# A change to a kernel

A Trainium2 kernel in Tile. Each change is traced through the code before it is run; then its result is given, and at the end why.

## The inputs

From the reference program:

~~~python
D_MODEL = 1024
BATCH = 1
SEQ = 256
DEPTH = 2
DEC_BATCH = 8
DEC_SEQ = 8
PAST_LEN = 2048
PAGE_SIZE = 128
N_POOL_GROUPS = 4
POOL_WINDOWS = (2, 4, 8, 16)
POOL_WIDTH = D_MODEL
POOL_GROUP_DIM = POOL_WIDTH // N_POOL_GROUPS
POOL_BUF = max(POOL_WINDOWS) - 1
CONV_WIDTH = D_MODEL
CONV_KERNEL = 31
CONV_BUF = CONV_KERNEL - 1
N_MEM = 256
XATTN_HEADS = 4
XATTN_HEAD_DIM = D_MODEL // XATTN_HEADS
XATTN_WIDTH = XATTN_HEADS * XATTN_HEAD_DIM
N_BRANCHES = 3
D_FF = 2816
EPS = 1e-6
IN_COLS = POOL_WIDTH + 2 * CONV_WIDTH + XATTN_WIDTH + N_BRANCHES * D_MODEL
kernel_name = "hybrid_pool_conv_xattn_macaron_decoder_step"
_drawn_inputs = setup_inputs
def setup_inputs(seed: int = 0) -> dict:
    key = jax.random.key(seed)
    ks = jax.random.split(key, 32)
    f32 = jnp.float32
    def nrm(k, shape, scale):
        return jax.random.normal(k, shape, f32) * scale
    def gain(k, shape):
        return 1.0 + 0.05 * jax.random.normal(k, shape, f32)
    return {
        "x_prompt": nrm(ks[0], (BATCH, SEQ, D_MODEL), 1.0),
        "x_sample": nrm(ks[1], (DEC_BATCH, DEC_SEQ, D_MODEL), 1.0),
        "mem_prompt": nrm(ks[2], (BATCH, N_MEM, D_MODEL), 1.0),
        "state_pool": nrm(ks[3], (DEPTH, DEC_BATCH, POOL_BUF, POOL_WIDTH), 1.0),
        "state_conv": nrm(ks[4], (DEPTH, DEC_BATCH, CONV_BUF, CONV_WIDTH), 0.5),
        "cache_mem_k": nrm(ks[5], (DEPTH, DEC_BATCH, N_MEM, XATTN_HEADS, XATTN_HEAD_DIM), 1.0),
        "cache_mem_v": nrm(ks[6], (DEPTH, DEC_BATCH, N_MEM, XATTN_HEADS, XATTN_HEAD_DIM), 1.0),
        "ffn1_norm": gain(ks[7], (DEPTH, D_MODEL)),
        "ffn1_w_gu": nrm(ks[8], (DEPTH, D_MODEL, 2 * D_FF), D_MODEL ** -0.5),
        "ffn1_w_down": nrm(ks[9], (DEPTH, D_FF, D_MODEL), D_FF ** -0.5),
        "mix_norm": gain(ks[10], (DEPTH, D_MODEL)),
        "w_in": nrm(ks[11], (DEPTH, D_MODEL, IN_COLS), D_MODEL ** -0.5),
        "mem_norm": gain(ks[12], (DEPTH, D_MODEL)),
        "w_mem_kv": nrm(ks[13], (DEPTH, D_MODEL, 2 * XATTN_WIDTH), D_MODEL ** -0.5),
        "w_pool": nrm(ks[14], (DEPTH, N_POOL_GROUPS, POOL_GROUP_DIM, POOL_GROUP_DIM), POOL_GROUP_DIM ** -0.5),
        "pool_scale": 0.5 + 0.1 * jax.random.normal(ks[15], (DEPTH, POOL_WIDTH), f32),
        "w_dw": nrm(ks[16], (DEPTH, CONV_KERNEL, CONV_WIDTH), CONV_KERNEL ** -0.5),
        "b_dw": nrm(ks[17], (DEPTH, CONV_WIDTH), 0.02),
        "conv_ln_g": gain(ks[18], (DEPTH, CONV_WIDTH)),
        "conv_ln_b": nrm(ks[19], (DEPTH, CONV_WIDTH), 0.02),
        "w_pw": nrm(ks[20], (DEPTH, CONV_WIDTH, D_MODEL), CONV_WIDTH ** -0.5),
        "w_out": nrm(ks[21], (DEPTH, D_MODEL, D_MODEL), D_MODEL ** -0.5),
        "ffn2_norm": gain(ks[22], (DEPTH, D_MODEL)),
        "ffn2_w_gu": nrm(ks[23], (DEPTH, D_MODEL, 2 * D_FF), D_MODEL ** -0.5),
        "ffn2_w_down": nrm(ks[24], (DEPTH, D_FF, D_MODEL), D_FF ** -0.5),
        "final_norm": gain(ks[25], (D_MODEL,)),
    }
def setup_inputs(seed=0):
    import zlib
    import numpy as np
    out = dict(_drawn_inputs(seed))
    spreads = {}
    factors = {'b_dw': 2.994, 'conv_ln_b': 6.845}
    for name, (base, spread) in spreads.items():
        noise = np.random.default_rng([zlib.crc32(name.encode()), seed]).standard_normal(out[name].shape)
        drawn = base * np.exp(spread * noise) if base else spread * noise
        out[name] = __import__('jax').numpy.asarray(drawn.astype(out[name].dtype))
    for name, factor in factors.items():
        out[name] = (out[name] * factor).astype(out[name].dtype)
    return out
~~~

## The kernel

This version passes the check below.

~~~python
from contextlib import ExitStack
import concourse.bass as bass
import concourse.tile as tile
from concourse import mybir
from concourse._compat import with_exitstack
F32 = mybir.dt.float32
F32R = mybir.dt.float32r
I32 = mybir.dt.int32
AF = mybir.ActivationFunctionType
ALU = mybir.AluOpType
AX = mybir.AxisListType
L = 2
P = 128
KB = 8
TP = 256
TS = 64
T = TP + TS
NJ = 22
NM = 256
POOLW = (2, 4, 8, 16)
CB = 30
PB = 15
TAPS = 31
ZW = CB + T + CB * 8
UW = PB + T + PB * 8
EPS = 1e-6
NRAW = 4
NW = 4
LA = 3
NBIG = 6
CONV_STEPS = 5
C_G1, C_GM, C_G2, C_GK, C_PS, C_BD, C_LG, C_LB, C_WD = 0, 8, 16, 24, 32, 40, 48, 56, 64
C_LAYER = 64 + TAPS * 8
C_GF = L * C_LAYER
C_CNT = C_GF + 8
C_ID = C_CNT + 64
C_ALL = C_ID + P
def stream_plan():
    at = {}
    nb = 0
    for l in range(L):
        nb += NJ * 24
        at.setdefault(nb // 16, []).append(("m", l))
        nb += 128 + 64 + 64 + 64
        for g in range(4):
            at.setdefault((nb + 16 + 16) // 16, []).append(("k", l, 2 * g))
            at.setdefault((nb + 32 + 16) // 16, []).append(("k", l, 2 * g + 1))
            nb += 36
        for b in range(8):
            at.setdefault((nb + 8 * b + 8 + 16) // 16, []).append(("v", l, b))
        nb += 64
        nb += 64 + 64 + 64
        nb += NJ * 24
    items = []
    for c in range(nb // 16):
        items += at.get(c, [])
        items.append(("w", c))
    return items
@with_exitstack
def trunk_kernel(
    ctx: ExitStack,
    tc: tile.TileContext,
    x_in: bass.AP,
    mem_in: bass.AP,
    w_in: bass.AP,
    kc_in: bass.AP,
    vc_in: bass.AP,
    sp_in: bass.AP,
    sc_in: bass.AP,
    c_in: bass.AP,
    y_out: bass.AP,
    po_out: bass.AP,
    co_out: bass.AP,
    mk_out: bass.AP,
    mv_out: bass.AP,
):
    nc = tc.nc
    const = ctx.enter_context(tc.tile_pool(name="const", bufs=1))
    rawp = ctx.enter_context(tc.tile_pool(name="raw", bufs=NRAW))
    wp = ctx.enter_context(tc.tile_pool(name="w", bufs=NW))
    hp = ctx.enter_context(tc.tile_pool(name="h", bufs=1))
    big = ctx.enter_context(tc.tile_pool(name="big", bufs=NBIG))
    tp = ctx.enter_context(tc.tile_pool(name="tmp", bufs=2))
    ps = ctx.enter_context(tc.tile_pool(name="ps", bufs=1, space=bass.MemoryType.PSUM))
    ctx.enter_context(tc.manual_schedule())
    uid = [0]
    def nm(s):
        uid[0] += 1
        return f"{s}_{uid[0]}"
    def bigt(shape, dt, s):
        return big.tile([P] + shape, dt, name=nm(s), tag="big")
    def t320(s):
        return tp.tile([P, T], F32, name=nm(s), tag="t320", bufs=6)
    def psum(tag, bufs):
        return ps.tile([P, 512], F32, name=nm(tag), tag=tag, bufs=bufs)
    def pmm():
        return psum("mm", 3)
    def pst():
        return psum("st", 2)
    cst = const.tile([P, C_ALL], F32, name="cst")
    nc.scalar.dma_start(cst[:, :], c_in[:, :])
    x = const.tile([P, KB, T], F32, name="x")
    for i in range(4):
        nc.sync.dma_start(x[:, 2 * i:2 * i + 2, :], x_in[:, 2 * i:2 * i + 2, :])
    ones = const.tile([P, P], F32, name="ones")
    nc.gpsimd.memset(ones[:, :], 1.0 / 1024.0)
    ident = cst[:, C_ID:C_ID + P]
    kt = const.tile([P, KB, NM], F32, name="kt")
    rmem = const.tile([P, NM], F32, name="rmem")
    rmcol = const.tile([P, 2], F32, name="rmcol")
    def ccol(l, off, i):
        c = l * C_LAYER + off + i
        return cst[:, c:c + 1]
    items = stream_plan()
    class Stream:
        def __init__(self):
            self.pos = 0
            self.live = 0
            self.raw = {}
            self.units = {}
            self.nsplit = 0
            self.nunits = 2 * sum(1 for it in items if it[0] == "w")
            self.blk = 0
            self.tick = -1
            self.pool_lo = 0
            self.lo_count = 0
        def issue(self):
            while self.pos < len(items) and self.live < NRAW:
                it = items[self.pos]
                t = rawp.tile([P, 2048], F32, name=nm("raw"), tag="raw")
                if it[0] == "w":
                    src = w_in[it[1]]
                elif it[0] == "m":
                    src = mem_in[:, :]
                elif it[0] == "k":
                    src = kc_in[it[1], it[2]]
                else:
                    src = vc_in[it[1], it[2]]
                nc.sync.dma_start(t[:, :], src)
                self.raw[it] = t
                self.pos += 1
                self.live += 1
        def piece(self, *it):
            assert it in self.raw, it
            return self.raw[it]
        def done(self, *it):
            del self.raw[it]
            self.live -= 1
            self.issue()
        def split(self, u):
            c, half = divmod(u, 2)
            raw = self.piece("w", c)[:, half * 1024:half * 1024 + 1024]
            hi = wp.tile([P, 1024], F32R, name=nm("whi"), tag="whi")
            lo = wp.tile([P, 1024], F32R, name=nm("wlo"), tag="wlo")
            nc.scalar.copy(hi[:, :], raw)
            self.lo_count += self.pool_lo
            eng = nc.vector
            if self.lo_count >= 1.0:
                self.lo_count -= 1.0
                eng = nc.gpsimd
            eng.tensor_tensor(out=lo[:, :], in0=raw, in1=hi[:, :].bitcast(F32), op=ALU.subtract)
            self.units[u] = (hi, lo)
            if half == 1:
                self.done("w", c)
        def unit(self, u):
            while self.tick < u:
                self.tick += 1
                run_deferred()
                while self.nsplit < min(self.nunits, self.tick + LA + 1):
                    self.split(self.nsplit)
                    self.nsplit += 1
                pump()
                self.units.pop(self.tick - 2, None)
            return self.units[u]
        def block(self):
            u, i = divmod(self.blk, 8)
            self.blk += 1
            hi, lo = self.unit(u)
            return hi[:, i * P:i * P + P], lo[:, i * P:i * P + P]
    later = []
    def defer(fn, n=1):
        later.append([n, fn])
    def run_deferred():
        ready = []
        for d in later:
            d[0] -= 1
            if d[0] <= 0:
                ready.append(d)
        for d in ready:
            later.remove(d)
            d[1]()
    def flush():
        while later:
            run_deferred()
    side = {}
    def pump():
        for name in list(side):
            gen, n = side[name]
            for _ in range(n):
                if next(gen, "end") == "end":
                    side.pop(name, None)
                    break
    def drain(name):
        if name in side:
            for _ in side[name][0]:
                pass
            side.pop(name, None)
    ws = Stream()
    def chain(out, xs, n):
        for i, (xh, xl) in enumerate(xs):
            hi, lo = ws.block()
            nc.tensor.matmul(out, hi, xh, start=(i == 0), stop=False)
            nc.tensor.matmul(out, hi, xl, start=False, stop=False)
            nc.tensor.matmul(out, lo, xh, start=False, stop=(i == len(xs) - 1))
    def rsqrt_ops(ms, n, out, tag):
        a = tp.tile([P, T], F32, name=nm("rx"), tag="rx", bufs=1)[:, :n]
        b = tp.tile([P, T], F32, name=nm("ry"), tag="ry", bufs=1)[:, :n]
        c = tp.tile([P, T], F32, name=nm("rt"), tag="rt", bufs=1)[:, :n]
        d = tp.tile([P, T], F32, name=nm("ru"), tag="ru", bufs=1)[:, :n]
        v = nc.vector
        v.tensor_scalar(out=a, in0=ms, scalar1=EPS, scalar2=None, op0=ALU.add)
        v.tensor_scalar(out=b.bitcast(I32), in0=a.bitcast(I32), scalar1=-0.5, scalar2=1597463007.0,
                        op0=ALU.mult, op1=ALU.add)
        yield
        v.tensor_tensor(out=c, in0=b, in1=b, op=ALU.mult)
        v.tensor_tensor(out=c, in0=c, in1=a, op=ALU.mult)
        yield
        v.tensor_scalar(out=d, in0=c, scalar1=0.375, scalar2=-1.25, op0=ALU.mult, op1=ALU.add)
        v.tensor_tensor(out=d, in0=d, in1=c, op=ALU.mult)
        v.scalar_tensor_tensor(out=b, in0=d, scalar=1.875, in1=b, op0=ALU.add, op1=ALU.mult)
        yield
        v.tensor_tensor(out=c, in0=b, in1=b, op=ALU.mult)
        v.scalar_tensor_tensor(out=c, in0=c, scalar=-0.5, in1=a, op0=ALU.mult, op1=ALU.mult)
        v.scalar_tensor_tensor(out=out, in0=c, scalar=1.5, in1=b, op0=ALU.add, op1=ALU.mult)
        yield
    def rsqrt_now(ms, n, out, tag):
        for _ in rsqrt_ops(ms, n, out, tag):
            pass
    class Stat:
        def __init__(self):
            self.acc = tp.tile([P, T], F32, name=nm("acc"), tag="acc", bufs=1)
            self.i = 0
        def add(self, src):
            if self.i == 0:
                nc.scalar.activation(self.acc[:, :], src, AF.Square)
            else:
                s = t320("sq")
                nc.scalar.activation(s[:, :], src, AF.Square)
                nc.vector.tensor_tensor(out=self.acc[:, :], in0=self.acc[:, :], in1=s[:, :], op=ALU.add)
            self.i += 1
    def mean_bc(acc, n):
        m = pst()
        nc.tensor.matmul(m[:, :n], ones[:, :], acc, start=True, stop=True)
        return m[:, :n]
    def split_scaled(xb, g, hi, lo):
        nc.scalar.mul(hi, xb, g)
        nc.vector.scalar_tensor_tensor(out=lo, in0=xb, scalar=g, in1=hi.bitcast(F32), op0=ALU.mult, op1=ALU.subtract)
    def split_plain(src, hi, lo):
        nc.scalar.copy(hi, src)
        nc.vector.tensor_tensor(out=lo, in0=src, in1=hi.bitcast(F32), op=ALU.subtract)
    def new_h():
        return (hp.tile([P, KB, T], F32R, name=nm("hhi"), tag="hhi"),
                hp.tile([P, KB, T], F32R, name=nm("hlo"), tag="hlo"))
    rstd = const.tile([P, T], F32, name="rstd")
    def hx(h):
        return [(h[0][:, k, :], h[1][:, k, :]) for k in range(KB)]
    def ffn(h, acc, on_block):
        xs = hx(h)
        hid = []
        for c in range(3):
            hid.append((bigt([8, T], F32R, "hidh"), bigt([8, T], F32R, "hidl")))
        def ref(j):
            return hid[j // 8][0][:, j % 8, :], hid[j // 8][1][:, j % 8, :]
        def stat():
            m = mean_bc(acc[:, :], T)
            rsqrt_now(m, T, rstd[:, :], "r")
        defer(stat, 2)
        for j in range(NJ):
            pg = pmm()
            chain(pg[:, :T], xs, T)
            sg = t320("sg")
            def ev_gate(pg=pg, sg=sg):
                nc.vector.tensor_tensor(out=sg[:, :], in0=pg[:, :T], in1=rstd[:, :], op=ALU.mult)
                nc.scalar.activation(sg[:, :], sg[:, :], AF.Silu)
            pu = pmm()
            if j == 0:
                chain(pu[:, :T], xs, T)
                ev_gate()
            else:
                ev_gate()
                chain(pu[:, :T], xs, T)
            up = t320("up")
            nc.vector.tensor_tensor(out=up[:, :], in0=pu[:, :T], in1=rstd[:, :], op=ALU.mult)
            nc.vector.tensor_tensor(out=up[:, :], in0=up[:, :], in1=sg[:, :], op=ALU.mult)
            def fin(j=j, up=up):
                split_plain(up[:, :], *ref(j))
            defer(fin)
        flush()
        refs = [ref(j) for j in range(NJ)]
        for o in range(KB):
            pd = pmm()
            chain(pd[:, :T], refs, T)
            nc.vector.scalar_tensor_tensor(out=x[:, o, :], in0=pd[:, :T], scalar=0.5, in1=x[:, o, :],
                                           op0=ALU.mult, op1=ALU.add)
            on_block(o)
    def deferred_norm(l, off):
        h = new_h()
        st = Stat()
        def on_block(o):
            split_scaled(x[:, o, :], ccol(l, off, o), h[0][:, o, :], h[1][:, o, :])
            st.add(x[:, o, :])
        return h, st, on_block
    def mem_operands(l, mh):
        raw = ws.piece("m", l)
        if l == 0:
            acc = tp.tile([P, T], F32, name=nm("macc"), tag="acc", bufs=1)
        for k in range(KB):
            src = raw[:, k * NM:(k + 1) * NM]
            split_scaled(src, ccol(l, C_GK, k), mh[0][:, k, :], mh[1][:, k, :])
            if l == 0:
                if k == 0:
                    nc.scalar.activation(acc[:, :NM], src, AF.Square)
                else:
                    s = t320("sq")
                    nc.scalar.activation(s[:, :NM], src, AF.Square)
                    nc.vector.tensor_tensor(out=acc[:, :NM], in0=acc[:, :NM], in1=s[:, :NM], op=ALU.add)
            yield
        ws.done("m", l)
        if l == 0:
            m = mean_bc(acc[:, :NM], NM)
            yield
            rsqrt_now(m, NM, rmem[:, :], "rm")
            m2 = pst()
            for i in range(2):
                nc.tensor.transpose(m2[:, i * P:(i + 1) * P], rmem[:, i * P:(i + 1) * P], ident)
            for i in range(2):
                nc.scalar.copy(rmcol[:, i:i + 1], m2[:, i * P:i * P + 1])
    def kv_keys(l, mh, o_list):
        for o in o_list:
            pk = pmm()
            chain(pk[:, :NM], [(mh[0][:, k, :], mh[1][:, k, :]) for k in range(KB)], NM)
            nc.vector.tensor_tensor(out=kt[:, o, :], in0=pk[:, :NM], in1=rmem[:, :], op=ALU.mult)
        if o_list[-1] == KB - 1:
            nc.gpsimd.dma_start(mk_out[l], kt[:, :, :])
    def kv_values(l, mh, vt):
        for half in range(2):
            pv = [pmm(), pmm()]
            for kp in range(4):
                assert ws.blk % 8 == 0
                hi, lo = ws.unit(ws.blk // 8)
                ws.blk += 8
                for kk in range(2):
                    k = 2 * kp + kk
                    wh, wl = hi[:, kk * 512:kk * 512 + 512], lo[:, kk * 512:kk * 512 + 512]
                    for mb in range(2):
                        sh = mh[0][:, k, mb * P:mb * P + P]
                        sl = mh[1][:, k, mb * P:mb * P + P]
                        nc.tensor.matmul(pv[mb][:, :], sh, wh, start=(k == 0), stop=False)
                        nc.tensor.matmul(pv[mb][:, :], sl, wh, start=False, stop=False)
                        nc.tensor.matmul(pv[mb][:, :], sh, wl, start=False, stop=(k == KB - 1))
            for mb in range(2):
                nc.scalar.mul(vt[:, mb, half * 512:half * 512 + 512], pv[mb][:, :], rmcol[:, mb:mb + 1])
        nc.gpsimd.dma_start(mv_out[l], vt[:, :, :])
    def conv_gen(l, z, ch, gate):
        ysum = tp.tile([P, T], F32, name=nm("ysum"), tag="ysum", bufs=1)
        y = [z[j // 4][:, j % 4, 0:T] for j in range(KB)]
        for j in range(KB):
            zt = z[j // 4][:, j % 4, :]
            acc = psum("cv", 2)
            w0, bd = ccol(l, C_WD, j), ccol(l, C_BD, j)
            nc.scalar.activation(acc[:, :TP], zt[:, 0:TP], AF.Identity, bias=bd, scale=w0)
            s0 = CB + TP + CB * 8
            nc.scalar.activation(acc[:, TP:T], zt[:, s0:s0 + TS], AF.Identity, bias=bd, scale=w0)
            yield
            for k in range(1, TAPS):
                w = ccol(l, C_WD, k * 8 + j)
                s0 = CB + TP + (CB - k) * 8
                nc.vector.scalar_tensor_tensor(out=acc[:, :TP], in0=zt[:, k:k + TP], scalar=w, in1=acc[:, :TP],
                                               op0=ALU.mult, op1=ALU.add)
                nc.vector.scalar_tensor_tensor(out=acc[:, TP:T], in0=zt[:, s0:s0 + TS], scalar=w, in1=acc[:, TP:T],
                                               op0=ALU.mult, op1=ALU.add)
                yield
            nc.scalar.copy(y[j], acc[:, :T])
            if j == 1:
                nc.vector.tensor_tensor(out=ysum[:, :], in0=acc[:, :T], in1=y[0], op=ALU.add)
            elif j > 1:
                nc.vector.tensor_tensor(out=ysum[:, :], in0=acc[:, :T], in1=ysum[:, :], op=ALU.add)
            yield
        for _ in range(2 * CONV_STEPS):
            yield
        mu = mean_bc(ysum[:, :], T)
        for _ in range(CONV_STEPS):
            yield
        st = Stat()
        for j in range(KB):
            nc.vector.tensor_tensor(out=y[j], in0=y[j], in1=mu, op=ALU.subtract)
            st.add(y[j])
            yield
        for _ in range(2 * CONV_STEPS):
            yield
        var = mean_bc(st.acc[:, :], T)
        for _ in range(CONV_STEPS):
            yield
        r = tp.tile([P, T], F32, name=nm("lnr"), tag="ysum", bufs=1)
        for _ in rsqrt_ops(var, T, r[:, :], "ln"):
            yield
        while "open" not in gate:
            yield
        ch.append((bigt([KB, T], F32R, "chi"), bigt([KB, T], F32R, "clo")))
        hi, lo = ch[0]
        for j in range(KB):
            yj = y[j]
            nc.vector.tensor_tensor(out=yj, in0=yj, in1=r[:, :], op=ALU.mult)
            nc.scalar.activation(yj, yj, AF.Silu, bias=ccol(l, C_LB, j), scale=ccol(l, C_LG, j))
            nc.scalar.copy(hi[:, j, :], yj)
            yield
            if j > 0:
                nc.vector.tensor_tensor(out=lo[:, j - 1, :], in0=y[j - 1], in1=hi[:, j - 1, :].bitcast(F32),
                                        op=ALU.subtract)
            yield
        nc.vector.tensor_tensor(out=lo[:, KB - 1, :], in0=y[KB - 1], in1=hi[:, KB - 1, :].bitcast(F32),
                                op=ALU.subtract)
    def softmax_rows(sc, n, e, small):
        mx, sm = small
        nc.vector.reduce_max(mx[:, :n], sc, axis=AX.X)
        nc.vector.tensor_scalar(out=mx[:, :n], in0=mx[:, :n], scalar1=-0.0625, scalar2=None, op0=ALU.mult)
        for i in range(n):
            nc.scalar.activation(e[:, i, :], sc[:, i, :], AF.Exp, bias=mx[:, i:i + 1], scale=0.0625,
                                 accum_out=sm[:, i:i + 1])
        yield
        nc.vector.reciprocal(sm[:, :n], sm[:, :n])
        for i in range(n):
            nc.vector.tensor_scalar(out=e[:, i, :], in0=e[:, i, :], scalar1=sm[:, i:i + 1], scalar2=None, op0=ALU.mult)
        yield
    def small2():
        return (tp.tile([P, 2], F32, name=nm("mx"), tag="mx", bufs=4),
                tp.tile([P, 2], F32, name=nm("sm"), tag="sm", bufs=4))
    def prompt_scores(q, h):
        sc = pst()
        s3 = sc[:, :].rearrange("p (b m) -> p b m", b=2)
        for tb in range(2):
            for e in range(2):
                nc.tensor.matmul(s3[:, tb, :], q[:, 2 * h + e, tb * P:tb * P + P], kt[:, 2 * h + e, :],
                                 start=(e == 0), stop=(e == 1))
        yield
        ex = tp.tile([P, 2, NM], F32, name=nm("ex"), tag="ex", bufs=2)
        yield from softmax_rows(s3, 2, ex, small2())
        yield
        tr = pst()
        for mb in range(2):
            for tb in range(2):
                nc.tensor.transpose(tr[:, mb * 256 + tb * P:mb * 256 + tb * P + P], ex[:, tb, mb * P:mb * P + P], ident)
        nc.scalar.copy(kt[:, 2 * h:2 * h + 2, :], tr[:, :].rearrange("p (b t) -> p b t", b=2))
        yield
    def sample_scores(l, qz, sc, b):
        g, bb = divmod(b, 4)
        raw = ws.piece("k", l, b)
        for e in range(2):
            for h in range(4):
                d = 2 * h + e
                nc.tensor.matmul(sc[32 * h:32 * h + 32, :NM], qz[:, g, d * P + 32 * bb:d * P + 32 * bb + 32],
                                 raw[:, d * NM:(d + 1) * NM], start=(bb == 0 and e == 0), stop=(bb == 3 and e == 1),
                                 tile_position=(0, 32 * h))
        ws.done("k", l, b)
    def sample_softmax(sc, pp):
        ex = tp.tile([P, 2, NM], F32, name=nm("exs"), tag="ex", bufs=2)
        yield from softmax_rows(sc[:, :NM].rearrange("p (o m) -> p o m", o=1), 1, ex, small2())
        yield
        tr = pst()
        for mb in range(2):
            nc.tensor.transpose(tr[:, mb * P:mb * P + P], ex[:, 0, mb * P:mb * P + P], ident)
        for mb in range(2):
            dst = pp[:, mb * 512:mb * 512 + 544].rearrange("p (b c) -> p b c", b=4)[:, :, :P]
            dst = dst.rearrange("p b (h s) -> p b h s", h=4)[:, :, :, :8]
            nc.scalar.copy(dst, tr[:, mb * P:mb * P + P].rearrange("p (h b t) -> p b h t", h=4, b=4))
        yield
    def sample_values(l, pp, po, b):
        bb = b % 4
        raw = ws.piece("v", l, b)
        for mb in range(2):
            for h in range(4):
                nc.tensor.matmul(po[32 * h:32 * h + 32, :256], pp[:, mb * 512 + bb * P + 32 * h:mb * 512 + bb * P + 32 * h + 32],
                                 raw[:, mb * 1024 + h * 256:mb * 1024 + h * 256 + 256],
                                 start=(bb == 0 and mb == 0), stop=(bb == 3 and mb == 1), tile_position=(0, 32 * h))
        ws.done("v", l, b)
    def sample_out(po, ats, g):
        ex = tp.tile([P, 2, NM], F32, name=nm("exo"), tag="ex", bufs=2)
        nc.scalar.copy(ex[:, 0, :], po[:, :256])
        yield
        tr = pst()
        for e in range(2):
            nc.tensor.transpose(tr[:, e * P:e * P + P], ex[:, 0, e * P:e * P + P], ident)
        for e in range(2):
            dst = ats[:, :, :].rearrange("p (h e) (t b) -> p e h b t", e=2, b=8)[:, e, :, 4 * g:4 * g + 4, :]
            nc.scalar.copy(dst, tr[:, e * P:e * P + P].rearrange("p (h b t) -> p h b t", h=4, b=4))
        yield
    def run(gen):
        for _ in gen:
            pass
    def mixer(l, h, acc, on_block):
        xs = hx(h)
        box = []
        def stat():
            rsqrt_now(mean_bc(acc[:, :], T), T, rstd[:, :], "r")
        def norm_gen():
            hn = new_h()
            box.append(hn)
            for k in range(KB):
                hf = t320("hf")
                nc.vector.scalar_tensor_tensor(out=hf[:, :], in0=x[:, k, :], scalar=ccol(l, C_GM, k), in1=rstd[:, :],
                                               op0=ALU.mult, op1=ALU.mult)
                nc.scalar.copy(hn[0][:, k, :], hf[:, :])
                yield
                nc.vector.tensor_tensor(out=hn[1][:, k, :], in0=hf[:, :], in1=hn[0][:, k, :].bitcast(F32),
                                        op=ALU.subtract)
                yield
        defer(stat, 2)
        z = [bigt([4, ZW], F32, "z") for _ in range(2)]
        mh = (bigt([KB, NM], F32R, "memh"), bigt([KB, NM], F32R, "meml"))
        vt = bigt([2, 1024], F32, "vt")
        for i in range(2):
            nc.gpsimd.memset(z[i][:, :, 0:CB], 0.0)
            nc.gpsimd.dma_start(z[i][:, :, CB + T:ZW], sc_in[l, :, 4 * i:4 * i + 4, :])
        ch, gate = [], []
        ws.pool_lo = 0.5
        for j in range(KB):
            pa = pmm()
            chain(pa[:, :T], xs, T)
            pg = pmm()
            chain(pg[:, :T], xs, T)
            sg = t320("sgv")
            za = t320("za")
            nc.vector.tensor_tensor(out=sg[:, :], in0=pg[:, :T], in1=rstd[:, :], op=ALU.mult)
            nc.scalar.activation(sg[:, :], sg[:, :], AF.Sigmoid)
            nc.vector.tensor_tensor(out=za[:, :], in0=pa[:, :T], in1=rstd[:, :], op=ALU.mult)
            def zfin(j=j, za=za, sg=sg):
                zj = z[j // 4][:, j % 4, :]
                nc.vector.tensor_tensor(out=zj[:, CB:CB + T], in0=za[:, :], in1=sg[:, :], op=ALU.mult)
                nc.gpsimd.dma_start(co_out[l, :, j, :], zj[:, TP:TP + CB + CB * 8])
                if j == 0:
                    side["conv"] = (conv_gen(l, z, ch, gate), CONV_STEPS)
            defer(zfin)
            if j == 1:
                side["mem"] = (mem_operands(l, mh), 1)
        flush()
        drain("mem")
        side["norm"] = (norm_gen(), 2)
        kv_keys(l, mh, list(range(KB)))
        kv_values(l, mh, vt)
        drain("norm")
        xs = hx(box[0])
        q = bigt([KB, TP], F32, "q")
        qz = bigt([2, 1056], F32, "qz")
        nc.gpsimd.memset(qz[:, :, :], 0.0)
        for o in range(KB):
            pq = pmm()
            chain(pq[:, :T], xs, T)
            nc.scalar.copy(q[:, o, :], pq[:, :TP])
            for g in range(2):
                dst = qz[:, g, o * P:o * P + 160].rearrange("p (b c) -> p b c", b=4)[:, :, :8]
                src = pq[:, TP:T].rearrange("p (t b) -> p b t", b=8)[:, 4 * g:4 * g + 4, :]
                nc.scalar.copy(dst, src)
        merged = bigt([KB, T], F32, "merged")
        ats = tp.tile([P, KB, TS], F32, name=nm("ats"), tag="ats", bufs=1)
        sgs = tp.tile([P, KB, TS], F32, name=nm("sgs"), tag="sgs", bufs=1)
        pps = []
        sc = None
        for g in range(4):
            ut = tp.tile([P, 2, UW], F32, name=nm("ut"), tag="ut", bufs=1)
            nc.gpsimd.memset(ut[:, :, 0:PB], 0.0)
            nc.gpsimd.dma_start(ut[:, :, PB + T:UW], sp_in[l, :, 2 * g:2 * g + 2, :])
            side["att"] = (prompt_scores(q, g), 1)
            for i in range(2):
                pu = pmm()
                chain(pu[:, :T], xs, T)
                nc.scalar.copy(ut[:, i, PB:PB + T], pu[:, :T])
            nc.gpsimd.dma_start(po_out[l, :, 2 * g:2 * g + 2, :], ut[:, :, TP:TP + PB + PB * 8])
            pl = (tp.tile([P, 2, T], F32R, name=nm("plh"), tag="plh", bufs=1),
                  tp.tile([P, 2, T], F32R, name=nm("pll"), tag="pll", bufs=1))
            def pool_gen(g=g, ut=ut, pl=pl):
                cur = ut
                e0 = PB + TP
                lo, hi, w = 0, UW, 1
                for lev in range(g + 1):
                    nx = tp.tile([P, 2, UW], F32, name=nm("us"), tag="us", bufs=2)
                    lo, hi = lo + w, hi - 8 * w
                    nc.vector.tensor_tensor(out=nx[:, :, lo:e0], in0=cur[:, :, lo:e0], in1=cur[:, :, lo - w:e0 - w],
                                            op=ALU.add)
                    nc.vector.tensor_tensor(out=nx[:, :, e0:hi], in0=cur[:, :, e0:hi],
                                            in1=cur[:, :, e0 + 8 * w:hi + 8 * w], op=ALU.add)
                    w *= 2
                    cur = nx
                    yield
                pf = tp.tile([P, 2, UW], F32, name=nm("us"), tag="us", bufs=2)[:, :, :T]
                nc.vector.scalar_tensor_tensor(out=pf[:, :, 16:], in0=cur[:, :, PB + 16:PB + T], scalar=1.0 / w,
                                               in1=ut[:, :, PB + 16:PB + T], op0=ALU.mult, op1=ALU.subtract)
                cn = cst[:, C_CNT + 16 * g:C_CNT + 16 * g + 16]
                for i in range(2):
                    nc.vector.tensor_tensor(out=pf[:, i, 0:16], in0=cur[:, i, PB:PB + 16], in1=cn, op=ALU.mult)
                nc.vector.tensor_tensor(out=pf[:, :, 0:16], in0=pf[:, :, 0:16], in1=ut[:, :, PB:PB + 16],
                                        op=ALU.subtract)
                yield
                nc.scalar.copy(pl[0][:, :, :], pf[:, :, :])
                nc.vector.tensor_tensor(out=pl[1][:, :, :], in0=pf[:, :, :], in1=pl[0][:, :, :].bitcast(F32),
                                        op=ALU.subtract)
                yield
            side["pool"] = (pool_gen(), 3)
            if g % 2 == 0:
                sc = psum("sa", 1)
            sample_scores(l, qz, sc, 2 * g)
            sga = []
            for i in range(2):
                pg = pmm()
                chain(pg[:, :T], xs, T)
                s = t320("sga")
                nc.scalar.activation(s[:, :], pg[:, :T], AF.Sigmoid)
                sga.append(s)
            drain("pool")
            sample_scores(l, qz, sc, 2 * g + 1)
            for i in range(2):
                pe = pmm()
                chain(pe[:, :T], [(pl[0][:, k, :], pl[1][:, k, :]) for k in range(2)], T)
                o = 2 * g + i
                nc.vector.scalar_tensor_tensor(out=merged[:, o, :], in0=pe[:, :T], scalar=ccol(l, C_PS, o),
                                               in1=sga[i][:, :], op0=ALU.mult, op1=ALU.mult)
            drain("att")
            if g % 2 == 1:
                pp = qz[:, g // 2, :]
                nc.gpsimd.memset(pp, 0.0)
                pps.append(pp)
                side["ss"] = (sample_softmax(sc, pp), 1)
        po = None
        for o in range(KB):
            pc = pmm()
            chain(pc[:, :T], xs, T)
            s = t320("sgc")
            nc.scalar.activation(s[:, :TP], pc[:, :TP], AF.Sigmoid)
            nc.scalar.activation(sgs[:, o, :], pc[:, TP:T], AF.Sigmoid)
            hd, e = divmod(o, 2)
            pv = pst()
            for mb in range(2):
                nc.tensor.matmul(pv[:, :TP], vt[:, mb, o * P:o * P + P], kt[:, 2 * hd + mb, :],
                                 start=(mb == 0), stop=(mb == 1))
            def ev(o=o, s=s, pv=pv):
                nc.vector.tensor_tensor(out=s[:, :TP], in0=pv[:, :TP], in1=s[:, :TP], op=ALU.mult)
                nc.vector.tensor_tensor(out=merged[:, o, :TP], in0=merged[:, o, :TP], in1=s[:, :TP], op=ALU.add)
            defer(ev)
            if o == 0:
                drain("ss")
            if o % 4 == 0:
                drain("so")
                po = psum("sa", 1)
            sample_values(l, pps[o // 4], po, o)
            if o % 4 == 3:
                side["so"] = (sample_out(po, ats, o // 4), 1)
        sgb = bigt([KB, T], F32, "sgb")
        gate.append("open")
        for o in range(KB):
            pb = pmm()
            chain(pb[:, :T], xs, T)
            nc.scalar.activation(sgb[:, o, :], pb[:, :T], AF.Sigmoid)
            if o == 2:
                drain("so")
                nc.vector.tensor_tensor(out=ats[:, :, :], in0=ats[:, :, :], in1=sgs[:, :, :], op=ALU.mult)
                nc.vector.tensor_tensor(out=merged[:, :, TP:T], in0=merged[:, :, TP:T], in1=ats[:, :, :], op=ALU.add)
        drain("conv")
        ws.pool_lo = 0
        chi, clo = ch[0]
        mg = (bigt([KB, T], F32R, "mgh"), bigt([KB, T], F32R, "mgl"))
        cx = [(chi[:, k, :], clo[:, k, :]) for k in range(KB)]
        for o in range(KB):
            pw = pmm()
            chain(pw[:, :T], cx, T)
            nc.vector.tensor_tensor(out=sgb[:, o, :], in0=pw[:, :T], in1=sgb[:, o, :], op=ALU.mult)
            nc.vector.tensor_tensor(out=merged[:, o, :], in0=merged[:, o, :], in1=sgb[:, o, :], op=ALU.add)
            split_plain(merged[:, o, :], mg[0][:, o, :], mg[1][:, o, :])
        mx = hx(mg)
        for o in range(KB):
            pw = pmm()
            chain(pw[:, :T], mx, T)
            nc.vector.tensor_tensor(out=x[:, o, :], in0=pw[:, :T], in1=x[:, o, :], op=ALU.add)
            on_block(o)
    ws.issue()
    h, st, on_block = deferred_norm(0, C_G1)
    for o in range(KB):
        on_block(o)
    for l in range(L):
        box = []
        def ffn1_block(o, l=l, box=box):
            if o == 0:
                box.append(deferred_norm(l, C_GM))
            box[0][2](o)
        ffn(h, st.acc, ffn1_block)
        h, st, _ = box[0]
        mbox = []
        def mix_block(o, l=l, box=mbox):
            if o == 0:
                box.append(deferred_norm(l, C_G2))
            box[0][2](o)
        mixer(l, h, st.acc, mix_block)
        h, st, _ = mbox[0]
        if l + 1 < L:
            nxt = []
            def ffn2_block(o, l=l):
                if o == 0:
                    nxt.append(deferred_norm(l + 1, C_G1))
                nxt[0][2](o)
            ffn(h, st.acc, ffn2_block)
            h, st, _ = nxt[0]
        else:
            fst = Stat()
            ffn(h, st.acc, lambda o: fst.add(x[:, o, :]))
    m = mean_bc(fst.acc[:, :], T)
    rsqrt_now(m, T, rstd[:, :], "rf")
    for o in range(KB):
        nc.vector.scalar_tensor_tensor(out=x[:, o, :], in0=x[:, o, :], scalar=cst[:, C_GF + o:C_GF + o + 1],
                                       in1=rstd[:, :], op0=ALU.mult, op1=ALU.mult)
        if o % 2 == 1:
            nc.sync.dma_start(y_out[:, o - 1:o + 1, :], x[:, o - 1:o + 1, :])
def _blocks(w):
    k, n = w.shape[0] // P, w.shape[1] // P
    return w.reshape(k, P, n, P).transpose(2, 0, 1, 3)
def _pack_weights(np, a):
    out = []
    def ffn(gu, down):
        b = _blocks(gu)
        out.append(np.stack([b[:NJ], b[NJ:]], axis=1).reshape(-1, P, P))
        out.append(_blocks(down).reshape(-1, P, P))
    for l in range(L):
        ffn(a["ffn1_w_gu"][l], a["ffn1_w_down"][l])
        kv = a["w_mem_kv"][l]
        b = _blocks(a["w_in"][l])
        out.append(np.stack([b[8:16], b[16:24]], axis=1).reshape(-1, P, P))
        out.append(_blocks(kv[:, :1024]).reshape(-1, P, P))
        v = kv[:, 1024:].reshape(KB, P, 2, 4, P).transpose(2, 0, 3, 1, 4)
        out.append(v.reshape(-1, P, P))
        out.append(b[24:32].reshape(-1, P, P))
        for g in range(4):
            out.append(b[2 * g:2 * g + 2].reshape(-1, P, P))
            out.append(b[32 + 2 * g:34 + 2 * g].reshape(-1, P, P))
            out.append(_blocks(a["w_pool"][l, g]).reshape(-1, P, P))
        out.append(b[48:56].reshape(-1, P, P))
        out.append(b[40:48].reshape(-1, P, P))
        out.append(_blocks(a["w_pw"][l]).reshape(-1, P, P))
        out.append(_blocks(a["w_out"][l]).reshape(-1, P, P))
        ffn(a["ffn2_w_gu"][l], a["ffn2_w_down"][l])
    w = np.concatenate(out)
    return np.ascontiguousarray(w.reshape(-1, 16, P, P).transpose(0, 2, 1, 3)).reshape(-1, P, 16 * P)
def _layouts(np, a):
    feat = lambda v: v.reshape(-1, KB, P).transpose(2, 0, 1)
    xs = a["x_sample"][:, ::-1].transpose(1, 0, 2).reshape(TS, 1024)
    xx = np.concatenate([a["x_prompt"][0], xs])
    lay = lambda m: np.ascontiguousarray(m.reshape(m.shape[0], KB, P).transpose(2, 1, 0))
    kc = a["cache_mem_k"].reshape(L, 8, NM, KB, P).transpose(0, 1, 4, 3, 2).reshape(L, 8, P, 2048)
    vc = a["cache_mem_v"].reshape(L, 8, 2, P, 1024).transpose(0, 1, 3, 2, 4).reshape(L, 8, P, 2048)
    state = lambda s: s[:, :, ::-1].reshape(L, 8, -1, KB, P).transpose(0, 4, 3, 2, 1).reshape(L, P, KB, -1)
    cols = []
    for l in range(L):
        for n in ("ffn1_norm", "mix_norm", "ffn2_norm", "mem_norm", "pool_scale", "b_dw", "conv_ln_g", "conv_ln_b"):
            cols.append(a[n][l].reshape(KB, P).T)
        cols.append(a["w_dw"][l].reshape(TAPS * KB, P).T)
    cols.append(a["final_norm"].reshape(KB, P).T)
    cnt = np.array([1.0 / min(i + 1, w) for w in POOLW for i in range(16)], np.float32)
    cols.append(np.broadcast_to(cnt, (P, 64)))
    cols.append(np.eye(P, dtype=np.float32))
    c = np.ascontiguousarray
    return {
        "x": c(lay(xx)), "mem": c(lay(a["mem_prompt"][0])).reshape(P, 2048), "w": _pack_weights(np, a),
        "kc": c(kc), "vc": c(vc), "sp": c(state(a["state_pool"])), "sc": c(state(a["state_conv"])),
        "cst": c(np.concatenate(cols, axis=1)),
    }
_OUTS = [("y", (P, KB, T)), ("po", (L, P, KB, PB * 9)), ("co", (L, P, KB, CB * 9)), ("mk", (L, P, KB, NM)),
         ("mv", (L, P, 2, 1024))]
def kernel(**inputs):
    import numpy as _np
    import concourse.bacc as _bacc
    import concourse.tile as _tile
    from concourse import mybir as _mybir
    from concourse.bass_utils import run_bass_kernel_spmd as _run
    nc = _bacc.Bacc("TRN2", target_bir_lowering=False, num_devices=1)
    data = _layouts(_np, {n: _np.asarray(v) for n, v in inputs.items()})
    arrays, args = {}, []
    for name in ("x", "mem", "w", "kc", "vc", "sp", "sc", "cst"):
        a = data[name]
        arrays[f"in_{name}"] = a
        args.append(nc.dram_tensor(f"in_{name}", a.shape, _mybir.dt.from_np(a.dtype), kind="ExternalInput").ap())
    for name, shape in _OUTS:
        args.append(nc.dram_tensor(f"out_{name}", shape, _mybir.dt.float32, kind="ExternalOutput").ap())
    with _tile.TileContext(nc) as tc:
        trunk_kernel(tc, *args)
    r = _run(nc, [arrays], core_ids=[0])
    y, po, co, mk, mv = (r.results[0][f"out_{n}"] for n, _ in _OUTS)
    c = _np.ascontiguousarray
    def prompt_rows(a):
        return c(a.transpose(0, 3, 2, 1)).reshape(L, 1, -1, 1024)
    def sample_rows(a):
        return c(a.reshape(L, P, KB, -1, 8)[:, :, :, ::-1].transpose(0, 4, 3, 2, 1)).reshape(L, 8, -1, 1024)
    y_prompt = c(y[:, :, :TP].transpose(2, 1, 0)).reshape(1, TP, 1024)
    y_sample = sample_rows(_np.stack([y[:, :, TP:]] * L))[0]
    k = c(mk.transpose(0, 3, 2, 1)).reshape(L, 1, NM, 4, 256)
    v = c(mv.transpose(0, 2, 1, 3)).reshape(L, 1, NM, 4, 256)
    return (y_prompt, y_sample, prompt_rows(po[..., :PB]), prompt_rows(co[..., :CB]), k, v,
            sample_rows(po[..., PB:]), sample_rows(co[..., CB:]))
~~~

## The check

Each version is built for the chip and then run in the instruction-level simulator with its race detector on. The run must end, and the outputs must be finite and agree with the reference within bounds. A version can fail by a data race, a semaphore race, a deadlock, NaN or inf, wrong values, a read of memory that it has not written, or a refusal by the build. The simulator fills memory that was never written with NaN and refuses most reads of bytes that still belong to an earlier tile. Tile gives a tile its slot at its first write; tiles of one tag take their slots in the order in which the code first writes them, while other ready work may be reordered; a deadlock over slots is found when the kernel is built.

## Change 1, to the kernel above

~~~diff
--- before.py
+++ after.py
@@ -28,7 +28,8 @@
 NW = 4
 LA = 3
 NBIG = 6
-CONV_STEPS = 5
+CONV_RATE = 2.5
+CONVS_RATE = 0.35
 C_G1, C_GM, C_G2, C_GK, C_PS, C_BD, C_LG, C_LB, C_WD = 0, 8, 16, 24, 32, 40, 48, 56, 64
 C_LAYER = 64 + TAPS * 8
 C_GF = L * C_LAYER
@@ -195,11 +196,15 @@
     side = {}
     def pump():
         for name in list(side):
-            gen, n = side[name]
-            for _ in range(n):
-                if next(gen, "end") == "end":
+            task = side[name]
+            task[2] += task[1]
+            while task[2] >= 1.0:
+                task[2] -= 1.0
+                if next(task[0], "end") == "end":
                     side.pop(name, None)
                     break
+    def start(name, gen, rate):
+        side[name] = [gen, rate, 0.0]
     def drain(name):
         if name in side:
             for _ in side[name][0]:
@@ -361,45 +366,82 @@
             for mb in range(2):
                 nc.scalar.mul(vt[:, mb, half * 512:half * 512 + 512], pv[mb][:, :], rmcol[:, mb:mb + 1])
         nc.gpsimd.dma_start(mv_out[l], vt[:, :, :])
-    def conv_gen(l, z, ch, gate):
+    def conv_lane(l, z, y, blocks, zdone, cdone):
+        for j in blocks:
+            while j not in zdone:
+                yield
+            zt = z[j // 4][:, j % 4, :]
+            acc = psum("cv", 2)
+            nc.scalar.activation(acc[:, :TP], zt[:, 0:TP], AF.Identity, bias=ccol(l, C_BD, j), scale=ccol(l, C_WD, j))
+            yield
+            yield
+            for k in range(1, TAPS):
+                nc.vector.scalar_tensor_tensor(out=acc[:, :TP], in0=zt[:, k:k + TP], scalar=ccol(l, C_WD, k * 8 + j),
+                                               in1=acc[:, :TP], op0=ALU.mult, op1=ALU.add)
+                yield
+            nc.scalar.copy(y[j][:, :TP], acc[:, :TP])
+            cdone.append(j)
+    def conv_sample(l, z, y, zdone, cdone, sdone):
+        for j in range(KB):
+            while j not in zdone:
+                yield
+            zt = z[j // 4][:, j % 4, CB + TP:ZW]
+            pr = tp.tile([P, 16, TS], F32, name=nm("pr"), tag="pr", bufs=1)
+            for half in range(2):
+                n = 16 - half
+                v = zt[:, half * 16 * 8:half * 16 * 8 + 1]
+                win = bass.AP(v.tensor, v.offset, [list(v.ap[0]), [8, n], [1, TS]])
+                w = ccol(l, C_WD, (CB - 16 * half) * 8 + j)
+                wv = bass.AP(w.tensor, w.offset, [list(w.ap[0]), [-8, n], [0, TS]])
+                if half == 1:
+                    nc.gpsimd.tensor_copy(pr[:, 15, :], pr[:, 0, :])
+                nc.gpsimd.tensor_tensor(out=pr[:, 0:n, :], in0=win, in1=wv, op=ALU.mult)
+                m = 8
+                while m:
+                    nc.gpsimd.tensor_tensor(out=pr[:, 0:m, :], in0=pr[:, 0:m, :], in1=pr[:, m:2 * m, :], op=ALU.add)
+                    m //= 2
+                yield
+            yield
+            while j not in cdone:
+                yield
+            nc.scalar.activation(y[j][:, TP:T], pr[:, 0, :], AF.Identity, bias=ccol(l, C_BD, j))
+            sdone.append(j)
+    def conv_gen(l, z, zdone, ch, gate):
         ysum = tp.tile([P, T], F32, name=nm("ysum"), tag="ysum", bufs=1)
         y = [z[j // 4][:, j % 4, 0:T] for j in range(KB)]
-        for j in range(KB):
-            zt = z[j // 4][:, j % 4, :]
-            acc = psum("cv", 2)
-            w0, bd = ccol(l, C_WD, j), ccol(l, C_BD, j)
-            nc.scalar.activation(acc[:, :TP], zt[:, 0:TP], AF.Identity, bias=bd, scale=w0)
-            s0 = CB + TP + CB * 8
-            nc.scalar.activation(acc[:, TP:T], zt[:, s0:s0 + TS], AF.Identity, bias=bd, scale=w0)
-            yield
-            for k in range(1, TAPS):
-                w = ccol(l, C_WD, k * 8 + j)
-                s0 = CB + TP + (CB - k) * 8
-                nc.vector.scalar_tensor_tensor(out=acc[:, :TP], in0=zt[:, k:k + TP], scalar=w, in1=acc[:, :TP],
-                                               op0=ALU.mult, op1=ALU.add)
-                nc.vector.scalar_tensor_tensor(out=acc[:, TP:T], in0=zt[:, s0:s0 + TS], scalar=w, in1=acc[:, TP:T],
-                                               op0=ALU.mult, op1=ALU.add)
-                yield
-            nc.scalar.copy(y[j], acc[:, :T])
-            if j == 1:
-                nc.vector.tensor_tensor(out=ysum[:, :], in0=acc[:, :T], in1=y[0], op=ALU.add)
-            elif j > 1:
-                nc.vector.tensor_tensor(out=ysum[:, :], in0=acc[:, :T], in1=ysum[:, :], op=ALU.add)
-            yield
-        for _ in range(2 * CONV_STEPS):
+        cdone, sdone = [], []
+        start("convs", conv_sample(l, z, y, zdone, cdone, sdone), CONVS_RATE)
+        lanes = [conv_lane(l, z, y, range(0, KB, 2), zdone, cdone), conv_lane(l, z, y, range(1, KB, 2), zdone, cdone)]
+        n = 0
+        nsum = 0
+        while lanes:
+            for i, lane in enumerate(list(lanes)):
+                if i == 1 and n < TAPS // 2:
+                    continue
+                if next(lane, "end") == "end":
+                    lanes.remove(lane)
+            n += 1
+            yield
+        while len(sdone) < KB:
+            yield
+        nc.vector.tensor_tensor(out=ysum[:, :], in0=y[0], in1=y[1], op=ALU.add)
+        for j in range(2, KB):
+            nc.vector.tensor_tensor(out=ysum[:, :], in0=ysum[:, :], in1=y[j], op=ALU.add)
+        yield
+        for _ in range(4):
             yield
         mu = mean_bc(ysum[:, :], T)
-        for _ in range(CONV_STEPS):
+        for _ in range(2):
             yield
         st = Stat()
         for j in range(KB):
             nc.vector.tensor_tensor(out=y[j], in0=y[j], in1=mu, op=ALU.subtract)
             st.add(y[j])
             yield
-        for _ in range(2 * CONV_STEPS):
+        for _ in range(4):
             yield
         var = mean_bc(st.acc[:, :], T)
-        for _ in range(CONV_STEPS):
+        for _ in range(2):
             yield
         r = tp.tile([P, T], F32, name=nm("lnr"), tag="ysum", bufs=1)
         for _ in rsqrt_ops(var, T, r[:, :], "ln"):
@@ -521,7 +563,7 @@
         for i in range(2):
             nc.gpsimd.memset(z[i][:, :, 0:CB], 0.0)
             nc.gpsimd.dma_start(z[i][:, :, CB + T:ZW], sc_in[l, :, 4 * i:4 * i + 4, :])
-        ch, gate = [], []
+        ch, gate, zdone = [], [], []
         ws.pool_lo = 0.5
         for j in range(KB):
             pa = pmm()
@@ -537,14 +579,15 @@
                 zj = z[j // 4][:, j % 4, :]
                 nc.vector.tensor_tensor(out=zj[:, CB:CB + T], in0=za[:, :], in1=sg[:, :], op=ALU.mult)
                 nc.gpsimd.dma_start(co_out[l, :, j, :], zj[:, TP:TP + CB + CB * 8])
+                zdone.append(j)
                 if j == 0:
-                    side["conv"] = (conv_gen(l, z, ch, gate), CONV_STEPS)
+                    start("conv", conv_gen(l, z, zdone, ch, gate), CONV_RATE)
             defer(zfin)
             if j == 1:
-                side["mem"] = (mem_operands(l, mh), 1)
+                start("mem", mem_operands(l, mh), 1)
         flush()
         drain("mem")
-        side["norm"] = (norm_gen(), 2)
+        start("norm", norm_gen(), 2)
         kv_keys(l, mh, list(range(KB)))
         kv_values(l, mh, vt)
         drain("norm")
@@ -569,7 +612,7 @@
             ut = tp.tile([P, 2, UW], F32, name=nm("ut"), tag="ut", bufs=1)
             nc.gpsimd.memset(ut[:, :, 0:PB], 0.0)
             nc.gpsimd.dma_start(ut[:, :, PB + T:UW], sp_in[l, :, 2 * g:2 * g + 2, :])
-            side["att"] = (prompt_scores(q, g), 1)
+            start("att", prompt_scores(q, g), 1)
             for i in range(2):
                 pu = pmm()
                 chain(pu[:, :T], xs, T)
@@ -604,7 +647,7 @@
                 nc.vector.tensor_tensor(out=pl[1][:, :, :], in0=pf[:, :, :], in1=pl[0][:, :, :].bitcast(F32),
                                         op=ALU.subtract)
                 yield
-            side["pool"] = (pool_gen(), 3)
+            start("pool", pool_gen(), 3)
             if g % 2 == 0:
                 sc = psum("sa", 1)
             sample_scores(l, qz, sc, 2 * g)
@@ -628,7 +671,7 @@
                 pp = qz[:, g // 2, :]
                 nc.gpsimd.memset(pp, 0.0)
                 pps.append(pp)
-                side["ss"] = (sample_softmax(sc, pp), 1)
+                start("ss", sample_softmax(sc, pp), 1)
         po = None
         for o in range(KB):
             pc = pmm()
@@ -652,7 +695,7 @@
                 po = psum("sa", 1)
             sample_values(l, pps[o // 4], po, o)
             if o % 4 == 3:
-                side["so"] = (sample_out(po, ats, o // 4), 1)
+                start("so", sample_out(po, ats, o // 4), 1)
         sgb = bigt([KB, T], F32, "sgb")
         gate.append("open")
         for o in range(KB):
@@ -663,7 +706,8 @@
                 drain("so")
                 nc.vector.tensor_tensor(out=ats[:, :, :], in0=ats[:, :, :], in1=sgs[:, :, :], op=ALU.mult)
                 nc.vector.tensor_tensor(out=merged[:, :, TP:T], in0=merged[:, :, TP:T], in1=ats[:, :, :], op=ALU.add)
-        drain("conv")
+        while "conv" in side:
+            pump()
         ws.pool_lo = 0
         chi, clo = ch[0]
         mg = (bigt([KB, T], F32R, "mgh"), bigt([KB, T], F32R, "mgl"))
~~~

### Trace

1. The diff, in order.
   - Constants: `CONV_STEPS` becomes `CONV_RATE = 2.5` and `CONVS_RATE = 0.35`.
   - `pump` keeps a fractional credit per task, and `start` builds the list.
   - `conv_lane`: prompt half of the convolution, PSUM tag "cv", columns `:TP`.
   - `conv_sample`: sample half on gpsimd, new SBUF tag "pr" `[P, 16, TS]` bufs=1, hand-built APs over z and cst.
   - `conv_gen`: drives two lanes, waits for `sdone`, sums y into "ysum", shorter idle waits.
   - `mixer`: `zdone` list, `start(...)` calls, and `drain("conv")` becomes `while "conv" in side: pump()`.

2. Scheduler. Can a task with rate 1 change its pace? `task[2] += 1` gives one step per pump, as before; rates 2 and 3 give 2 and 3. At 2.5 the steps alternate 2, 3. On "end" the entry is popped and the loop breaks. `start("convs", ...)` runs inside a pump that iterates over `list(side)`, so the dict may grow.

3. Sample window arithmetic. ZW = 30+320+240 = 590, and `zt = z[..., 286:590]` has 304 columns. The old tap k read relative offset (30-k)*8. Half 0 has rows i=0..15 at 8i with weight column (30-i)*8+j, so k = 30-i. Half 1 starts at 128 with n=15, giving i=16..30, weight (14)*8+j stepping by -8, k=14..0. The last element is 240+63 = 303, inside the row. Dim 0 is copied from the original AP, so the partition step is legal.

4. Tree sum. Half 0 fills 16 rows and folds with m=8,4,2,1 into row 0. Half 1 copies row 0 to row 15, writes rows 0..14, and folds 16 rows again. Every row read has been written. Each add stays within its own partition, so the Q7 split at 16 partitions never crosses cores. All operands are SBUF, which GpSimd needs. In place, output row r uses input row r and row r+m, and r+m is not written by that instruction.

5. Does y overwrite z too early? `y[j][:, :TP]` writes columns 0..255. Prompt taps read 0..285 and are over in that lane; sample reads start at 286. `y[j][:, TP:T]` writes 256..319, touching both regions, and comes after `while j not in cdone` and after both halves. The `co_out` DMA reads 256..525 and is traced earlier in `zfin`, so the tracked write-after-read covers it.

6. PSUM "cv" with two slots. A block costs 2+30 = 32 lane steps. Lane 0 starts blocks at about 0, 32, 64, 96; lane 1 starts after n reaches 15 and then at about 47, 79, 111. Each lane copies its tile out before taking the next, so at most two are live. Only `:TP` is written and read.

7. Could conv hold an "st" slot beside two others? `mu` needs eight `sdone` entries. Each j costs at least 3 sample steps, so about 24 steps at 0.35, near 69 pumps. The remaining z units give about 14, keys and values 16, q 8, pool groups 18, gates 16: 72. The `pv` plus `tr` overlaps fall near pumps 56 and 60, before `mu`. The late `drain("so")` is near 67 with no `pv` live. No three-way hold appears.

8. Can the closing loop spin for ever? `pump` advances both "conv" and "convs"; `cdone` fills from the lanes, `sdone` from the sample task, and `gate` was opened earlier. It ends. After it, `ch[0]` exists. Big slots at the gate: z0, z1, merged live, with sgb, chi, clo making 6; mg waits for z, whose last reads are traced by then.

9. Space. The new tag takes 16*64*4 = 4096 bytes per partition, and no buffer shrinks, so the total must be formed.
   - const: cst 824 columns = 3296; x 10240; ones 512; kt 8192; rmem 1024; rmcol padded 32; rstd 1280. Sum 24576.
   - raw: 4*8192 = 32768.
   - w: 2 tags*4*4096 = 32768.
   - h: 2*10240 = 20480.
   - big: the largest tile is 8*320*4 = 10240 (z is 9440), six slots = 61440.
   - Subtotal 172032.

10. tmp pool, per partition.
   - t320 6*1280 = 7680; rx, ry, rt, ru 5120; acc 1280; ysum 1280.
   - ex 2*2048 = 4096; mx and sm 2*4*32 = 256; ats and sgs 4096.
   - ut 2*455*4 = 3640, padded 3648; us two of these, 7296; plh and pll 5120.
   - Sum 39872 before the change. Whole kernel before: 211904.
   - With "pr": 43968, whole kernel 216000.

11. The limit. The Trainium skill's SBUF page gives 224 KiB active per partition on trn2, less 16 KiB for DMA-descriptor scratch, so about 208 KiB = 212992 bytes. The earlier version fits with 1088 bytes to spare. The new one exceeds it by 3008. Could padding explain the excess? Dropping all padding saves 24 bytes on ut and us, 24 on rmcol and 192 on mx and sm, 240 in all, far too little. Could "pr" share space? It has its own tag in a pool opened for the whole kernel, and the other tags keep their slots. No pool closes early, since all are entered on `ctx`.

12. Weighing. The conv rewrite itself traces as sound: indices, weight order, overwrite guards and slots all close. The one fault is the space total, certain on every schedule and met at build time, before any instruction runs. The remaining doubt is the word "about" on the usable size; an allocator that gave back the scratch would let this through. The forecast is a refusal for lack of SBUF space.

Verdict before the run: the build refuses it (chance of passing: 14 in 100).

### Result

The version was refused by the build.

~~~text
ValueError: Not enough space for pool "tmp" with 42.9375 kb per partition, max_allocated=0 in MemoryType.SB. There was 39.84375 kb per partition left
  Pool allocated at kernel.py:84
  line 834, in kernel: trunk_kernel(tc, *args)
~~~

## Trying a fix

Steps 9 to 11 found it. The message's 42.9375 kb is step 10's 43968 bytes for pool "tmp"; only 39.84375 kb, or 40800 bytes, was left. If the 4096-byte "pr" alone is to make room, it must shrink by 3168 bytes. Three rows, 768 bytes, keep the gpsimd path.

~~~diff
--- before.py
+++ after.py
@@ -387,19 +387,17 @@
                 yield
             zt = z[j // 4][:, j % 4, CB + TP:ZW]
-            pr = tp.tile([P, 16, TS], F32, name=nm("pr"), tag="pr", bufs=1)
-            for half in range(2):
-                n = 16 - half
-                v = zt[:, half * 16 * 8:half * 16 * 8 + 1]
+            pr = tp.tile([P, 3, TS], F32, name=nm("pr"), tag="pr", bufs=1)
+            for s in range(15):
+                i = 2 * s + 1 if s else 0
+                n = 2 if s else 3
+                v = zt[:, i * 8:i * 8 + 1]
                 win = bass.AP(v.tensor, v.offset, [list(v.ap[0]), [8, n], [1, TS]])
-                w = ccol(l, C_WD, (CB - 16 * half) * 8 + j)
+                w = ccol(l, C_WD, (CB - i) * 8 + j)
                 wv = bass.AP(w.tensor, w.offset, [list(w.ap[0]), [-8, n], [0, TS]])
-                if half == 1:
-                    nc.gpsimd.tensor_copy(pr[:, 15, :], pr[:, 0, :])
-                nc.gpsimd.tensor_tensor(out=pr[:, 0:n, :], in0=win, in1=wv, op=ALU.mult)
-                m = 8
-                while m:
-                    nc.gpsimd.tensor_tensor(out=pr[:, 0:m, :], in0=pr[:, 0:m, :], in1=pr[:, m:2 * m, :], op=ALU.add)
-                    m //= 2
-                yield
+                nc.gpsimd.tensor_tensor(out=pr[:, 3 - n:3, :], in0=win, in1=wv, op=ALU.mult)
+                for m in range(1, 3):
+                    nc.gpsimd.tensor_tensor(out=pr[:, 0, :], in0=pr[:, 0, :], in1=pr[:, m, :], op=ALU.add)
+                if s in (7, 14):
+                    yield
             yield
             while j not in cdone:
~~~

"tmp" falls to 40640 bytes, 160 below the 40800 left. The first group covers three taps and fourteen more cover two each, 31 in all; the last window still ends at column 303. Two yields per block remain, so pump timing holds. The risk is a fault the refusal hid: the negative-step weight view, or an "st" or "t320" slot taken in a bad order. Those weigh less than the cured space total. Chance of passing: 80 in 100.

The patched version passed the check.

The run confirms that "tmp" now fits and the outputs agree; no chip ran it. The patch cures the fault. It gives up the 16-row fold: 45 gpsimd instructions per block replace 11. "Two yields per block remain" counts only those in the loop; a third follows it. An untried place is the tag "ysum", unwritten until `sdone` is full, which could hold five rows.

## Why change 1 failed

The rule that decides is the allocator's, shown by its message: a pool's whole demand must fit what the other pools leave. Without `offset=`, each tag reserves its own `bufs` slots, whether or not their uses overlap in time. Before the change no tag "pr" existed, and the tags of "tmp" stayed 928 bytes under that limit.

On a chip. The build refuses this version, so no program exists and nothing reaches a chip.

The trace in hindsight. The forecast was right. Steps 9 to 11 decided it, and step 10's total for "tmp" is exact. Step 11 is false in two numbers: "1088 bytes to spare" should be 928 (40800 − 39872), and "exceeds it by 3008" should be 3168 (43968 − 40800). Both come from taking 212992 as the budget; 172032 plus 40800 is 212832, and the printed lines do not explain the other 160 bytes. Step 12's doubt about "about" is settled: the allocator did not give the scratch back. The refused version ran none of the convolution. The patched version ran the lanes, guards and pump changes of steps 2 and 5 to 8 and passed; the 16-row fold of step 4 was replaced.

To carry over. When a change adds a tile under a new tag to a pool in a nearly full SBUF, add up every tag as slots times largest padded tile and compare with what the other pools leave, even if the new tile is only 4 KiB.
